# A change to a kernel

A Trainium2 kernel in raw Bass. Each change is traced through the code before it is run; then its result is given, and at the end why.

## The inputs

From the reference program:

~~~python
D_MODEL = 1024
BATCH = 1
SEQ = 512
DEPTH = 1
N_Q_HEADS = 16
N_KV_HEADS = 4
HEAD_DIM = 64
WINDOW = 128
ATTN_BLOCK = 128
ROPE_THETA = 500000.0
ROPE_DIM = HEAD_DIM // 4
HGRN_HEADS = 8
HGRN_DK = 128
HGRN_DV = 128
HGRN_CHUNK = 64
D_FF = 2816
ATTN_WIDTH = N_Q_HEADS * HEAD_DIM
KV_WIDTH = N_KV_HEADS * HEAD_DIM
HGRN_KWIDTH = HGRN_HEADS * HGRN_DK
HGRN_VWIDTH = HGRN_HEADS * HGRN_DV
IN_WIDTHS = (ATTN_WIDTH, KV_WIDTH, KV_WIDTH, HGRN_KWIDTH, HGRN_KWIDTH, HGRN_VWIDTH, HGRN_VWIDTH, D_MODEL, D_MODEL)
D_IN = sum(IN_WIDTHS)
DEEPNORM_ALPHA = (2 * DEPTH) ** 0.25
DEEPNORM_BETA = (8 * DEPTH) ** -0.25
LN_EPS = 1e-5
RMS_EPS = 1e-6
NEG_INF = -1e30
_first_inputs = first_inputs
_narrow_inputs = first_inputs
MIX_WIDTH = D_MODEL // 2
N_BRANCH = 4
EPS = 1e-6
RWKV_HEAD_DIM = 64
RWKV_HEADS = MIX_WIDTH // RWKV_HEAD_DIM
RWKV_DECAY_LORA = 64
RWKV_A_LORA = 64
RWKV_G_LORA = 128
RWKV_DECAY_SCALE = 0.6065306597
RWKV_GN_EPS = 64e-5
GLA_HEADS = 4
GLA_DV = MIX_WIDTH
def setup_inputs(seed=0):
    out = dict(first_inputs(seed))
    for name, value in second_inputs(seed + 1).items():
        if name != "x":
            out[name + "_2"] = value
    for name, value in third_inputs(seed + 2).items():
        if name != "x":
            out[name + "_3"] = value
    return out
def setup_inputs(seed=0):
    import zlib
    import numpy as np
    out = dict(_drawn_inputs(seed))
    spreads = {}
    factors = {'mlstm_i_bias_2': 200.0,
     'gm_ln_g_3': 25.336,
     'gm_ln_b_3': 27.659,
     'gm_b_s_3': 25.994,
     'fox_b_f_3': 46.544,
     'final_norm_g_3': 21.509,
     'ffn_norm_g_3': 3.215,
     'ffn_conv_b_3': 3.1,
     'fox_w_qkvf_3': 8.0,
     'fox_w_o_3': 8.0}
    for name, (base, spread) in spreads.items():
        noise = np.random.default_rng([zlib.crc32(name.encode()), seed]).standard_normal(out[name].shape)
        drawn = base * np.exp(spread * noise) if base else spread * noise
        out[name] = __import__('jax').numpy.asarray(drawn.astype(out[name].dtype))
    for name, factor in factors.items():
        out[name] = (out[name] * factor).astype(out[name].dtype)
    return out
~~~

## The kernel

This version passes the check below. Parts that the changes do not touch are left out, as marked.

~~~python
from contextlib import ExitStack
import math
import numpy as np
import concourse.bass as bass
from concourse import mybir
F32 = mybir.dt.float32
F32R = mybir.dt.float32r
ACT = mybir.ActivationFunctionType
ALU = mybir.AluOpType
AX_X = mybir.AxisListType.X
P = 128
S = 512
TT = S // P
D = 1024
DT = D // P
D_FF = 2816
FT = D_FF // P
CHUNK = 64
NC = S // CHUNK
# ... lines 20 to 84 left out
def room(nc, stack, name, shape, dtype):
    t = stack.enter_context(nc.sbuf_tensor(name, shape, dtype))
    fill = -((4 * math.prod(shape[1:]) + 31) // 32 * 32) % LINE // 4
    if fill:
        stack.enter_context(nc.sbuf_tensor(f"{name}_fill", [P, fill], dtype))
    return t
class Stage:
# ... lines 92 to 105 left out
    def ps(self, name, shape):
        return self.stack.enter_context(self.nc.psum_tensor(f"{self.name}_{name}", shape, F32))
# ... lines 108 to 124 left out
    def wait(self, eng, name, r=0):
        eng.wait_ge(self.sem, r * len(self.names) + self.names.index(name) + 1)
# ... lines 127 to 130 left out
    def done(self, ins, name):
        assert name in self.names
        ins.then_inc(self.sem, 1)
# ... lines 134 to 140 left out
    def wait(self, eng, name, r=0):
        eng.wait_ge(self.sem, self.at(name, r))
    def stands(self, name, r):
        return name in (self.odd if r % 2 else self.even)
    def done(self, ins, name):
        assert name in self.even
        ins.then_inc(self.sem, 1)
# ... lines 148 to 154 left out
        self.nc, self.table, self.column, self.ring = nc, table, column, ring
    def tab(self, name, part=P):
        at, width = TABLE_AT[name]
        return self.table[0:part, at:at + width]
    def col(self, name, i=0, n=1):
        at = COLUMN_AT[name] + i
        return self.column[:, bass.ds(at, n)]
# ... lines 162 to 172 left out
    def wait(self, eng, k):
        if self.ready:
            sem, count = self.ready
            eng.wait_ge(sem, count(k))
class Ring:
    RAW, SLOTS = 2, 3
    LOADED, READY = 4, 2
    def __init__(self, nc, stack):
# ... lines 181 to 185 left out
        self.landed = [stack.enter_context(nc.semaphore(f"w_landed{j}")) for j in range(self.RAW)]
        self.rounded, self.parted, self.used = (stack.enter_context(nc.semaphore(f"w_{n}")) for n in ("rounded", "parted", "used"))
# ... lines 188 to 230 left out
    def rest(self, eng, s):
        if self.mine(s):
            raw, _, lo, value = self.views(s)
            eng.wait_ge(self.rounded, s + 1)
            eng.tensor_tensor(lo, raw, value, ALU.subtract).then_inc(self.parted, 1)
# ... lines 236 to 250 left out
    def products(self, pe, s, out, x, kt, ks, k0=0, start=True, stop=True, fresh=False):
        slot = s % self.SLOTS
        if ks[0] == 0:
            pe.wait_ge(self.parted, s + 1)
        for k in ks:
            if fresh:
                x.wait(pe, k0 + k)
            for n, (w, v) in enumerate(((self.hi, x.hi), (self.hi, x.lo), (self.lo, x.hi))):
                last = pe.matmul(out, w[:, slot, tile_cols(k)], v[:, k0 + k, :], start=start and k == 0 and n == 0,
                                 stop=stop and k == kt - 1 and n == 2)
        if ks[-1] == kt - 1:
            last.then_inc(self.used, 1)
class Ahead:
    def __init__(self, st, c, x, w_d, n, inbox, banks, bias=None):
        self.c, self.x, self.n, self.ring = c, x, n, c.ring
        self.inbox, self.banks, self.bias = inbox, banks, bias or {}
# ... lines 267 to 278 left out
    def tensor(self, pe, r, m, some=None):
        some = range(DT) if some is None else some
        if some[0] == 0:
            self.wait_moved(pe, (r - 1) * self.per + m - len(self.banks) + 1)
        self.ring.products(pe, self.pieces[r, m], self.banks[m % len(self.banks)], self.x, DT, some)
    def tensor_share(self, pe, r, share, shares):
        n = self.per * DT // shares
        for m in range(self.per):
            some = [k for k in range(DT) if share * n <= m * DT + k < (share + 1) * n]
            if some:
                self.tensor(pe, r, m, some=some)
    def move(self, act, r, m):
        act.wait_ge(self.ring.used, self.pieces[r, m] + 1)
        bank = self.banks[m % len(self.banks)]
        if m in self.bias:
            act.activation(self.inbox[m], bank, ACT.Identity, bias=self.bias[m](r)).then_inc(self.moved, 1)
        else:
            act.activation(self.inbox[m], bank, ACT.Copy).then_inc(self.moved, 1)
    def landed(self, eng, r, m=None):
        self.wait_moved(eng, r * self.per if m is None else (r - 1) * self.per + m + 1)
def windowed(c, name, x, w_d, y, box, qb, kb, vb, sinks, next_inputs, following):
    nc = c.nc
    scale, pairs, units, wide = 0.125, DT, 8, 2 * P
    with Stage(nc, name) as st:
# ... lines 303 to 310 left out
        scored, topped, scaled, maxed, sunk, exped, summed, inverted, normed, transposed, copied, weighed, stored, outed, parted = (
# ... lines 312 to 316 left out
        bias = {"q": qb, "k": kb, "v": vb}
# ... lines 318 to 357 left out
        with nc.Block() as block:
# ... lines 359 to 442 left out
            def _(act):
                act.preload_act_table_set("exp_and_others")
                def move(n):
                    tile = tiles[n]
                    act.wait_ge(c.ring.used, pieces[n] + 1)
                    if n < own:
                        to, add = box[:, home[tile], :], bias[tile[0]](tile[1])
                    else:
                        _, to, add = next_inputs[n - own]
                    act.activation(to, pj[:, n % 2, :], ACT.Identity, bias=add).then_inc(moved, 1)
# ... lines 453 to 571 left out
def forgetting(c, name, x, w_d, y, forget, rs, box, following):
    nc = c.nc
    scale, pairs, units = 0.125, DT, 8
    with Stage(nc, name) as st:
# ... lines 576 to 584 left out
        scored, topped, maxed, exped, inverted, normed, transposed, copied, weighed, stored, outed, parted = (
            st.sem(n) for n in ("scored", "topped", "maxed", "exped", "inverted", "normed", "transposed", "copied", "weighed",
# ... lines 587 to 614 left out
        with nc.Block() as block:
# ... lines 616 to 633 left out
            def _(pe):
# ... lines 635 to 682 left out
                for U in range(last):
# ... lines 684 to 688 left out
                    pe.wait_ge(normed, U + 1)
# ... lines 690 to 712 left out
            def _(act):
                act.preload_act_table_set("exp_and_others")
                def place(p):
# ... lines 716 to 719 left out
                    for h in range(2):
                        act.activation(vz[:, p % 2, h, :, halves[h]], turned[:, :, halves[h]], ACT.Copy).then_inc(v_ready, 1)
# ... lines 722 to 728 left out
                def norms(U):
                    n = blocks(U) * P
                    act.wait_ge(inverted, U + 1)
                    act.activation(prob[:, U % 2, 0:n], prob[:, U % 2, 0:n], ACT.Copy, scale=rinv[:, U:U + 1]).then_inc(normed, 1)
                def copies(U):
# ... lines 734 to 737 left out
                    act.activation(probT[:, U % 4, 0:n], tr[:, slot(U // units, U % units + 1), 0:n], ACT.Copy).then_inc(copied, 1)
                def store(p):
# ... lines 740 to 742 left out
                    act.activation(out[:, :], o[:, :], ACT.Copy).then_inc(stored, 1)
                for h in range(2):
                    act.activation(qz[halves[h], 0, h, :], box[halves[h], 0, :], ACT.Copy).then_inc(q_ready, 1)
# ... lines 746 to 762 left out
            def _(dve):
# ... lines 764 to 779 left out
                def maxima(U):
# ... lines 781 to 784 left out
                    dve.tensor_scalar(nmax[:, U:U + 1], top[:, U:U + 1], -scale, None, ALU.mult).then_inc(maxed, 1)
# ... lines 786 to 829 left out
    q(act.activation(u, u, ACT.Exp, scale=-1.0))
    return act.activation(u, u, ACT.Ln, bias=1.0)
def causal_conv(dve, q, out, pad, taps, weight, bias, done=None):
# ... lines 833 to 843 left out
    def done(self, ins, name):
        ins.then_inc(self.sems[name], 1)
    def wait(self, eng, name, r, i=None):
        i = self.per[name] - 1 if i is None else i
        eng.wait_ge(self.sems[name], r * self.per[name] + i + 1)
def rwkv(c, st, banks, b, block, x, w_d, up_d, y, lora, keep, kept, spare, gate_d, part_out, pad, following):
    st.sb("pad_held", [P, 3, S + 1])
    up = st.sb("up", [P, 4, 3, P])
    rkv = st.sb("rkv", [P, 3, S])
    ld, g, gp, aa, kn, tmp, gg, rhat, ahat, winv, wfull, bhat, khat = (
# ... lines 854 to 858 left out
    landed, achain, chain, pre, stowed = (st.sem(n) for n in ("landed", "achain", "chain", "pre", "stowed"))
    steps = LEVELS - 1
    ev = Events(st, lora_up=1, gates=1, kshifted=1, squared=1, normed=1, decays=1, exps=1, clamped=1, rooted=1, hats=1,
# ... lines 862 to 865 left out
                meaned=1, centred=1, csquared=1, varied=1, croot=1, scaled=1, affine=1, stored=1)
    ring, gate_left = c.ring, st.sem("gate_left")
    ahead = Ahead(st, c, x, w_d, 4, [pad[:, n, 1:] for n in range(3)], [b[7][:, :]])
    beside = {}
    for p in range(4):
        beside[p, 0] = ring.add(gate_d[p, 0])
        if p < 3:
            ahead.add(p + 1, 0, w_d[p + 1, :, 0, :])
        beside[p, 1] = ring.add(gate_d[p, 1])
# ... lines 875 to 881 stand in the diff
        return b[n][:, :].rearrange(by_tile, t=TT)
    def inner(k, n):
# ... lines 884 to 893 left out
    def _(sp):
        sp.dma_start(up[:, :, :, :], up_d.rearrange("r p n f -> p r n f")).then_inc(landed, 16)
        sp.dma_start(kept, keep).then_inc(stowed, 16)
        ring.load_from(sp, ring.base)
# ... lines 898 to 919 stand in the diff
                for n in range(2):
                    for h in range(2):
# ... lines 922 to 951 left out
                ev.done(last, "side_made")
            def turn(src, done):
# ... lines 954 to 959 stand in the diff
                    ev.wait(pe, f"updated{k}", p, i)
                    ev.done(blocks(k, 0, level[i % 2], tri), f"part{k}")
# ... lines 962 to 987 left out
            for k in range(2):
                ev.wait(pe, f"updated{k}", p)
                for h in range(2):
                    for swap in range(2):
                        for t in (2 * k, 2 * k + 1):
                            for out, r_, rows in ((0, ta, heads[swap]), (1, tnv, heads[1 - swap])):
# ... lines 994 to 999 stand in the diff
                for h in range(2):
# ... lines 1001 to 1004 left out
            for n in range(NC - 1):
# ... lines 1006 to 1021 left out
            for n in range(1, NC - 1):
# ... lines 1023 to 1025 left out
                if n <= TT:
                    t = n - 1
                    for h in range(2):
                        for m in range(2):
                            rows = heads[m]
# ... lines 1031 to 1039 stand in the diff
                    n = slot - h
                    if not 0 < n < NC:
                        continue
                    if n == NC - 1 and h == 0:
                        ev.wait(pe, "state", p)
# ... lines 1045 to 1055 stand in the diff
        q = InOrder(act, achain)
        act.wait_ge(pre, 1)
        act.activation(lora[0:64, 1, :], lora[0:64, 1, :], ACT.Tanh).then_inc(pre, 1)
        act.activation(lora[:, 2, :], lora[:, 2, :], ACT.Sigmoid).then_inc(pre, 1)
# ... lines 1060 to 1078 stand in the diff
            ev.done(act.activation(gp[:, :], gp[:, :], ACT.Exp), "exps")
            ev.wait(act, "clamped", p)
            q(act.activation(tmp[:, :], tmp[:, :], ACT.Ln))
            ev.done(act.activation(tmp[:, :], tmp[:, :], ACT.Exp, scale=-0.5), "rooted")
# ... lines 1083 to 1085 left out
            if not last_round:
                ring.round(act, beside[p, 0] + 4)
            ev.wait(act, "turned", p)
            q.free(act.activation(v[:, :, :], bank(4), ACT.Copy))
            ev.done(act.activation(ta[:, :, :], bank(5), ACT.Copy), "tcopied")
            for i in range(steps):
                for k in range(2):
                    ev.wait(act, f"part{k}", p, i)
                    ev.done(act.activation(of(k, part), inner(k, 0), ACT.Copy), f"lpart{k}")
                if i == 0:
                    ev.wait(act, "bturned", p)
                    ev.done(act.activation(bt[:, :, :], bank(6), ACT.Copy), "bcopied")
                if i == 1:
                    ev.wait(act, "kturned", p)
                    q.free(act.activation(kt[:, :, :], bank(6), ACT.Copy))
# ... lines 1101 to 1109 left out
            ev.done(act.activation(ta[:, :, :], bank(0), ACT.Copy, scale=-1.0), "ta_here")
            if not last_round:
                ahead.move(act, p + 1, 2)
                ring.round(act, beside[p, 0] + 7)
            ev.wait(act, "mixed", p)
            ev.done(act.activation(by_chunk(kn)[:, 1, :, :], b[3][:, 0:S // 2].rearrange("p (t f) -> p t f", t=TT), ACT.Copy),
                    "gathered1")
# ... lines 1117 to 1123 stand in the diff
            ev.done(act.activation(kn[:, :], kn[:, :], ACT.Identity, scale=c.col("gn_g", p), bias=c.col("gn_b", p)), "affine")
        each_round(4, body)
    @block.vector
    def _(dve):
        q = InOrder(dve, chain)
        for n in (1, 2):
            q(dve.tensor_tensor(tmp[:, 1:S], lora[:, n, 0:S - 1], lora[:, n, 1:S], ALU.subtract))
# ... lines 1131 to 1134 left out
            else:
                last.then_inc(pre, 1)
        q(dve.memset(pad[:, :, 0:1], 0.0))
        q.free(dve.memset(gt[:, :, :], 0.0))
        ring.rest_first(dve)
# ... lines 1140 to 1146 stand in the diff
                    ev.done(last, done)
# ... lines 1148 to 1161 stand in the diff
            q(dve.scalar_tensor_tensor(rkv[:, 1, :], ld[:, :], 1.0, rkv[:, 1, :], ALU.add, ALU.mult))
            ev.wait(dve, "exps", p)
            q.free(dve.tensor_tensor(rhat[:, :], rkv[:, 0, :], wfull[:, :], ALU.mult))
            q.free(dve.tensor_tensor(khat[:, :], rkv[:, 1, :], winv[:, :], ALU.mult))
            ev.wait(dve, "rooted", p)
            q(dve.tensor_tensor(kn[:, :], kn[:, :], tmp[:, :], ALU.mult))
            q.free(dve.tensor_tensor(ahat[:, :], kn[:, :], gp[:, :], ALU.mult))
            q(dve.tensor_tensor(bhat[:, :], aa[:, :], winv[:, :], ALU.mult))
            q.free(dve.tensor_tensor(bhat[:, :], bhat[:, :], kn[:, :], ALU.mult))
            ev.done(dve.scalar_tensor_tensor(tmp[:, :], rkv[:, 0, :], c.col("r_k", p), rkv[:, 1, :], ALU.mult, ALU.mult), "hats")
            if first:
                dve.wait_ge(stowed, 16)
            for k in range(2):
                ev.wait(dve, "mt_made", p, k)
                q.free(dve.tensor_tensor(of(k, mt), inner(k, 0), wide("own_strict"), ALU.mult))
                q(dve.tensor_tensor(of(k, tri), inner(k, 1), wide("level0_turned"), ALU.mult))
                q.free(dve.tensor_tensor(of(k, inv), of(k, mt), wide("level0"), ALU.mult))
# ... lines 1179 to 1182 left out
            ev.done(dve.tensor_tensor(aa[:, :], rkv[:, 2, :], b[6][:, :], ALU.mult), "bonused")
# ... lines 1184 to 1188 left out
                        "sided")
            for i in range(steps):
                if i < steps - 1:
                    for k in range(2):
                        ev.done(dve.tensor_tensor(of(k, level[(i + 1) % 2]), of(k, mt), wide(f"level{i + 2}"), ALU.mult), f"level{k}")
                if i == 0 or not last_round and i in (1, 2, 4):
                    ring.rest(dve, beside[p, 0] + (3, 4, 5, None, 6)[i])
                for k in range(2):
                    ev.wait(dve, f"tp{k}", p, i)
                    ev.wait(dve, f"updated{k}", p, i)
                    if i < steps - 1:
# ... lines 1200 to 1232 left out
                    ev.done(dve.tensor_tensor(by_chunk(rhat), by_chunk(rhat), first_half(0).rearrange("p n (t f) -> p n t f", t=TT),
                                              ALU.add), "rfolded")
# ... lines 1235 to 1242 stand in the diff
            ev.wait(dve, "affine", p)
            q(dve.tensor_tensor(kn[:, :], kn[:, :], aa[:, :], ALU.add))
            q(dve.tensor_tensor(kn[:, :], kn[:, :], gg[:, :], ALU.mult))
            q(dve.tensor_copy(y.hi[:, p, :], kn[:, :]))
            ev.done(dve.tensor_tensor(y.lo[:, p, :], kn[:, :], y.value[:, p, :], ALU.subtract), "stored")
        each_round(4, body)
# ... lines 1249 to 1251 left out
class Flow:
    BANKS = 6
    def __init__(self, c, st, on_pool=False):
        self.c, self.st, self.ring, self.on_pool = c, st, c.ring, on_pool
        self.acc, self.stat = st.ps("acc", [P, self.BANKS, S]), st.ps("stat", [P, 2, S])
        self.done = st.sem("done")
        self.achain, self.dchain = st.sem("achain"), st.sem("dchain")
        self.tiles, self.bank, self.holder = 0, 0, [0] * self.BANKS
    def rest(self, dve, s):
        if not self.on_pool:
            self.ring.rest(dve, s)
# ... lines 1263 to 1274 left out
        self.first, self.n = flow.tiles, len(tiles)
# ... lines 1276 to 1291 left out
    def tensor(self, pe, after=None):
        seen = set()
        def piece(s, t, p, ks):
            if ks[0] == 0 and p.start and p.bank == 0 and self.freed[t]:
                pe.wait_ge(self.flow.done, self.freed[t])
            fresh = (id(p.x), p.k0 + ks[0]) not in seen
            self.flow.ring.products(pe, s, self.acc(t, p.bank), p.x, p.kt, ks, p.k0, p.start, p.stop, fresh)
            seen.update((id(p.x), p.k0 + k) for k in ks)
        head = self.pieces[:self.together]
        if self.together > 1:
            for k in range(head[0][2].kt):
                for s, t, p in head:
                    piece(s, t, p, [k])
        for n, (s, t, p) in enumerate(self.pieces):
            if n >= self.together or self.together == 1:
                piece(s, t, p, range(p.kt))
            if after and n in after:
                after[n](pe)
# ... lines 1310 to 1343 left out
class ConvGLU(Linear):
# ... lines 1345 to 1352 left out
    def tap(self, act, t, side):
# ... lines 1354 to 1358 left out
        act.activation(out[:, i, :], self.pad[:, 2 * i + side, 0:S], ACT.Identity, scale=w(0, t), bias=b(t)).then_inc(self.tapped, 1)
# ... lines 1360 to 1408 left out
class Centred(Linear):
    def __init__(self, flow, name, w_d, src, kt, x, alpha, total, squares, sq, landed=None):
        super().__init__(flow, name, [row_pieces(0, src, w_d[t], kt) for t in range(DT)])
        self.landed = landed
        self.x, self.alpha, self.total, self.squares, self.sq = x, alpha, total, squares, sq
        self.squared, self.summed = self.sem("squared"), self.sem("summed")
    def act_epilogue(self, act, t):
# ... lines 1416 to 1418 left out
        act.activation(self.sq[:, t % 2, :] if t else self.squares[:, :], self.x[:, t, :], ACT.Square).then_inc(self.squared, 1)
    def dve_epilogue(self, dve, q, t):
        x = self.x
        self.wait_made(dve, t)
        if self.landed:
            dve.wait_ge(self.landed[t], 16)
        self.finish(dve.scalar_tensor_tensor(x[:, t, :], x[:, t, :], self.alpha, self.acc(t), ALU.mult, ALU.add))
        dve.wait_ge(self.flow.done, self.first + t + 1)
        if 0 < t < DT - 1:
            q(dve.tensor_tensor(self.total[:, :], x[:, 0, :] if t == 1 else self.total[:, :], x[:, t, :], ALU.add))
            dve.wait_ge(self.squared, t + 1)
# ... lines 1430 to 1432 left out
class LayerNorm:
    def __init__(self, flow, name, before, x, rs, small, g, b, pair=None, sq=None):
        self.flow, self.name, self.before, self.x, self.pair, self.rs, self.small = flow, name, before, x, pair, rs, small
        self.g, self.b, self.sq = g, b, sq
        self.first = flow.tiles
# ... lines 1438 to 1440 left out
        self.stated, self.msq, self.varied, self.rooted, self.centred, self.scaled, self.normed, self.hid, self.squared, self.summed = (
            flow.st.sem(f"{name}_{n}") for n in
            ("stated", "msq", "varied", "rooted", "centred", "scaled", "normed", "hid", "squared", "summed"))
    def tensor(self, pe):
        f, before, ones = self.flow, self.before, self.flow.c.tab("ones")
        pe.wait_ge(before.summed, DT - 2)
        pe.matmul(f.stat[:, 0, :], ones, before.total[:, :], start=True, stop=False)
        pe.matmul(f.stat[:, 1, :], ones, before.squares[:, :], start=True, stop=False)
        pe.wait_ge(f.done, before.first + DT)
        pe.matmul(f.stat[:, 0, :], ones, self.x[:, DT - 1, :], start=False, stop=True)
        pe.wait_ge(before.squared, DT)
        pe.matmul(f.stat[:, 1, :], ones, before.sq[:, (DT - 1) % 2, :], start=False, stop=True).then_inc(self.stated, 1)
    def tensor_squares(self, pe, root):
        pe.wait_ge(self.varied, 1)
        for k in range(DT):
            pe.wait_ge(self.squared, k + 1)
            last = pe.matmul(self.flow.stat[:, 1, :], self.flow.c.tab("ones"), self.sq[:, k % 2, :], start=k == 0, stop=k == DT - 1)
            last.then_inc(root.stated if k == DT - 1 else self.summed, 1)
    def scalar(self, act, q):
# ... lines 1460 to 1462 left out
        act.activation(self.small[:, :], f.stat[:, 0, :], ACT.Square, scale=1.0 / D).then_inc(self.msq, 1)
        act.wait_ge(self.varied, 1)
        q(act.activation(self.rs[:, :], self.rs[:, :], ACT.Ln))
        act.activation(self.rs[:, :], self.rs[:, :], ACT.Exp, scale=-0.5).then_inc(self.rooted, 1)
        for k in range(DT + 1):
            if k < DT:
                act.wait_ge(self.scaled, k + 1)
                act.activation(x[:, k, :], x[:, k, :], ACT.Identity, scale=self.g(k), bias=self.b(k)).then_inc(self.normed, 1)
            if k:
                act.wait_ge(self.normed, k)
                if self.pair is not None:
                    act.activation(self.pair.hi[:, k - 1, :], x[:, k - 1, :], ACT.Copy).then_inc(self.hid, 1)
                else:
                    if k >= 3:
                        act.wait_ge(self.summed, k - 2)
                    act.activation(self.sq[:, (k - 1) % 2, :], x[:, k - 1, :], ACT.Square).then_inc(self.squared, 1)
    def vector(self, dve, q):
# ... lines 1480 to 1483 left out
        dve.tensor_tensor(self.rs[:, :], self.rs[:, :], self.small[:, :], ALU.subtract).then_inc(self.varied, 1)
        ahead, behind = 3, 2
        for k in range(DT + ahead + behind):
            if k < DT:
                dve.scalar_tensor_tensor(x[:, k, :], f.stat[:, 0, :], -1.0 / D, x[:, k, :], ALU.mult, ALU.add).then_inc(self.centred, 1)
            j = k - ahead
            if 0 <= j < DT:
                if j == 0:
                    dve.wait_ge(self.rooted, 1)
                dve.wait_ge(self.centred, j + 1)
# ... lines 1494 to 1496 left out
    def rest(self, dve, k):
        dve.wait_ge(self.hid, k + 1)
        dve.tensor_tensor(self.pair.lo[:, k, :], self.x[:, k, :], self.pair.value[:, k, :],
                          ALU.subtract).then_inc(self.flow.done, 1)
class Residual(Linear):
    def __init__(self, flow, name, w_d, src, kt, x, squares, sq, g=None, pair=None, gf=None, squares_f=None, landed=None):
        super().__init__(flow, name, [row_pieces(0, src, w_d[t], kt) for t in range(DT)])
        self.landed = landed
        self.x, self.squares, self.sq, self.g, self.pair, self.gf, self.squares_f = x, squares, sq, g, pair, gf, squares_f
        self.made, self.hid, self.squared, self.summed = (self.sem(n) for n in ("made", "hid", "squared", "summed"))
# ... lines 1507 to 1509 left out
    def act_epilogue(self, act, t):
        self.wait_sum(act, t)
        if self.pair is not None:
            act.activation(self.pair.hi[:, t, :], self.x[:, t, :], ACT.Copy, scale=self.g(t)).then_inc(self.hid, 1)
        for n, out in enumerate([self.squares, self.squares_f][:self.per]):
# ... lines 1515 to 1521 left out
            act.activation(out, self.x[:, t, :], ACT.Square, scale=self.gf(t) if n else 1.0).then_inc(self.squared, 1)
    def dve_epilogue(self, dve, q, t):
        x = self.x
        self.wait_made(dve, t)
        if self.landed:
            dve.wait_ge(self.landed[t], 16)
# ... lines 1528 to 1548 left out
    def __init__(self, flow, name, before, squares, rs, count, width=D, bank=0):
        self.flow, self.before, self.squares, self.rs, self.count, self.width = flow, before, squares, rs, count, width
        self.bank = bank
        self.stated, self.varied, self.rooted = (flow.st.sem(f"{name}_{n}") for n in ("stated", "varied", "rooted"))
    def tensor(self, pe):
        f = self.flow
        pe.wait_ge(self.before.summed, self.count)
        pe.matmul(f.stat[:, 0, :], f.c.tab("ones"), self.squares[:, :], start=True, stop=True).then_inc(self.stated, 1)
# ... lines 1557 to 1567 left out
        self.flow, self.before, self.r1, self.rs = flow, before, r1, rs
        self.stated, self.varied, self.rooted, self.ready = (
            flow.st.sem(f"{name}_{n}") for n in ("stated", "varied", "rooted", "ready"))
    def tensor(self, pe):
        f = self.flow
        pe.wait_ge(self.before.summed, 2 * (DT - 1))
        pe.matmul(f.stat[:, 0, :], f.c.tab("ones"), self.before.squares[:, :], start=True, stop=True)
        pe.matmul(f.stat[:, 1, :], f.c.tab("ones"), self.before.squares_f[:, :], start=True, stop=True).then_inc(self.stated, 1)
# ... lines 1576 to 1592 left out
class Normalise:
    def __init__(self, flow, name, x, n, rs, g, pair, tmp):
        self.flow, self.x, self.n, self.rs, self.g, self.pair, self.tmp = flow, x, n, rs, g, pair, tmp
        self.first = flow.tiles
# ... lines 1597 to 1603 left out
    def rest(self, dve, k):
        dve.wait_ge(self.hid, k + 1)
        dve.scalar_tensor_tensor(self.pair.lo[:, k, :], self.tmp[:, k % 2, :], self.g(k), self.pair.value[:, k, :], ALU.mult,
                                 ALU.subtract).then_inc(self.flow.done, 1)
# ... lines 1608 to 1618 left out
        self.rs, self.out, self.tmp, self.func, self.made = rs, out, tmp, func, self.sem("made")
# ... lines 1620 to 1648 left out
        self.x, self.landed, self.pair = x, landed, pair
# ... lines 1650 to 1661 left out
        self.first, self.s0, self.banks, self.freed = flow.tiles, flow.ring.taken, [], []
# ... lines 1663 to 1684 left out
        first = self.flow.stat[:, 1, :].rearrange("p (t f) -> p t f", t=TT)[:, :, 0:1]
        dve.tensor_copy(self.column[:, :, :], first).then_inc(self.placed, 1)
    def tensor(self, pe, after=None):
        f, ring = self.flow, self.flow.ring
        for r in range(self.CHUNKS):
            for j in range(self.PIECES):
                s = self.s0 + self.PIECES * r + j
                slot, end = s % ring.SLOTS, j == self.PIECES - 1
                pe.wait_ge(ring.parted, s + 1)
                for t in range(TT):
                    if j == 0 and self.freed[TT * r + t]:
                        pe.wait_ge(f.done, self.freed[TT * r + t])
                    for k in range(2):
                        if r == 0 and t == 0:
                            self.x.wait(pe, 2 * j + k)
                        for n, (a_, w_) in enumerate(((self.x.hi, ring.hi), (self.x.lo, ring.hi), (self.x.hi, ring.lo))):
                            last = pe.matmul(self.acc(r, t), a_[:, 2 * j + k, tile_cols(t)], w_[:, slot, k * S:(k + 1) * S],
                                             start=j == 0 and k == 0 and n == 0, stop=end and k == 1 and n == 2)
                    if end and t < TT - 1:
                        last.then_inc(self.made, 1)
                last.then_inc(ring.used, 1)
                if after and (r, j) in after:
                    after[r, j](pe)
# ... lines 1708 to 1733 left out
class Mixing:
# ... lines 1735 to 1737 left out
        self.flow, self.x, self.rs, self.tmp, self.v, self.rows, self.u, self.ws, self.bs = flow, x, rs, tmp, v, rows, u, ws, bs
        self.wsum, self.shift, self.mean, self.rstd, self.mixed, self.pair = wsum, shift, mean, rstd, mixed, pair
        st = flow.st
        self.n = self.GROUPS * self.PER
        self.first, self.s0 = flow.tiles, flow.ring.taken
        self.u_done, self.done = [], []
# ... lines 1744 to 1761 left out
        self.landed, self.varied, self.rooted, self.ready, self.masked, self.summed, self.made, self.gated, self.hid, self.ready_too = (
            st.sem(f"{name}_{n}") for n in
            ("landed", "varied", "rooted", "ready", "masked", "summed", "made", "gated", "hid", "ready_too"))
# ... lines 1765 to 1788 left out
    def tensor(self, pe):
        f = self.flow
        for step in range(self.n + self.LAG):
            if step < self.n:
                if self.u_freed[step]:
                    pe.wait_ge(f.done, self.u_freed[step])
                f.ring.products(pe, self.s0 + step, self.u_acc(step), self.x, DT, range(DT))
            m = step - self.LAG
            if m < 0:
                continue
            if self.freed[m]:
                pe.wait_ge(f.done, self.freed[m])
            for t in range(TT):
                if m == 0:
                    pe.wait_ge(*((self.ready, t + 1) if t < 2 else (self.ready_too, t - 1)))
                last = pe.matmul(self.acc(m)[:, tile_cols(t)], self.v[:, m, t, :], self.group(self.ws, m // self.PER),
                                 start=True, stop=True)
            last.then_inc(self.made, 1)
# ... lines 1807 to 1825 left out
    def rest(self, dve, m):
        dve.wait_ge(self.hid, m + 1)
        dve.tensor_tensor(self.pair.lo[:, m, :], self.mixed[:, m % 2, :], self.pair.value[:, m, :],
                          ALU.subtract).then_inc(self.flow.done, 1)
# ... lines 1830 to 1871 left out
        self.squared, self.summed = flow.st.sem(f"{name}_squared"), flow.st.sem(f"{name}_summed")
# ... lines 1873 to 1886 left out
        self.rs, self.out, self.row, self.neg, self.bias = rs, out, row, neg, bias
# ... lines 1888 to 1891 left out
        act.activation(row, row, ACT.Identity, bias=self.bias).then_inc(self.biased, 1)
# ... lines 1893 to 1895 left out
        q(act.activation(row, row, ACT.Exp, scale=-1.0))
        act.activation(row, row, ACT.Ln, bias=1.0).then_inc(self.soft, 1)
# ... lines 1898 to 1913 left out
class Side:
    def __init__(self, c, st, banks, on_pool=False):
        self.c, self.st, self.banks, self.ring, self.on_pool = c, st, banks, c.ring, on_pool
# ... lines 1917 to 1922 left out
    def input(self, x, source, out, bias=None):
# ... lines 1924 to 1928 left out
    def sigmoid(self, x, w_d, out, bias=0.0):
# ... lines 1930 to 1933 left out
    def gate_of(self, x, w_d, bias=0.0):
# ... lines 1935 to 1955 left out
    def tensor(self, pe, steps):
        for _ in range(steps):
            if self.at_step == len(self.pieces):
                return
            s = self.at_step
            _, x, _, kt, _, _ = self.pieces[s]
            k, out = self.step, self.banks[s % 2]
            if k == 0 and s >= 2:
                pe.wait_ge(*self.free[s - 2])
            self.ring.products(pe, self.base + s, out, x, kt, [k], fresh=True)
            self.step += 1
            if self.step == kt:
                self.at_step, self.step = s + 1, 0
# ... lines 1969 to 1971 left out
    def rest(self, dve, s):
        if not self.on_pool:
            self.ring.rest(dve, self.base + s)
# ... lines 1975 to 2009 left out
class Branch:
    HEADS = 4
    def __init__(self, side, name, low, y):
        self.side, self.c, self.name, self.low, self.y = side, side.c, name, low, y
        self.inputs, self.beside = [], []
# ... lines 2015 to 2019 left out
        first, last = self.beside[h]
        return sum(kt for _, _, _, kt, _, _ in self.side.pieces[first:last])
class Lanes:
# ... lines 2023 to 2033 left out
        self.pre, self.u, self.one = pre, soft, one
# ... lines 2035 to 2046 left out
    def scalar(self, act, q, b):
        c, pre, u = self.c, self.pre, self.u
# ... lines 2049 to 2058 left out
    def vector(self, dve, q):
        pre, u, one = self.pre, self.u, self.one
# ... lines 2061 to 2094 left out
class Chunked(Branch):
# ... lines 2096 to 2109 left out
    def stops(self, h, n):
        some = [21 * min(n, 56) // 56] + [7 * min(n, 56) // 56] * 3
# ... lines 2112 to 2254 left out
        self.pre, self.fup = sb("pre", [P, S]), sb("fup", [P, 2, P])
# ... lines 2256 to 2291 left out
class Hgrn(Chunked):
    HEADS, LOG, RATE = 8, ACT.Ln, 1.0
# ... lines 2294 to 2442 left out
class Ssd(Branch):
# ... lines 2444 to 2456 left out
    def tensor(self, pe, b):
        c, side, steps, conv, e, xz, lanes = self.c, self.side, self.steps, self.conv, self.e, self.xz, self.lanes
        for i in range(self.HEADS):
            n = self.steps_beside(i)
            x_at, b_at, c_at = self.place(i)
            pe.wait_ge(self.picked, 2 * (i + 1))
            if i:
                steps.wait(pe, "stored", i - 1)
            for h in range(2):
                last = pe.matmul(b[4 + h][:, :], self.pick[:, h, :], lanes.cs[:, :], start=True, stop=True)
            steps.done(last, "rows")
            pe.wait_ge(self.activated, i + 1)
            for t in range(TT):
                last = pe.transpose(b[0][:, tile_cols(t)], conv[:, x_at, tile_cols(t)], c.tab("ident"))
            if i % 2 == 0:
                for j in range(TT):
                    last = pe.matmul(self.scores(b, j), conv[:, b_at, tile_cols(j)], conv[:, c_at, j * P:S], start=True, stop=True)
            steps.done(last, "turned")
            side.tensor(pe, n * 60 // 100)
            pe.wait_ge(self.expd, 8 * i + 8)
            for h in range(2):
                for j in range(TT):
                    pe.wait_ge(self.weighted, 8 * i + 4 * h + j + 1)
                    last = pe.matmul(b[5][:, j * P:S], xz[:, h, j, :], e[j][:, h, :],
                                     start=h == 0 and j == 0, stop=h == 1 and j == TT - 1)
            steps.done(last, "mixed")
            side.tensor(pe, n - n * 60 // 100)
# ... lines 2484 to 2530 left out
    def vector(self, dve, q, b):
# ... lines 2532 to 2534 left out
        for i in range(self.HEADS):
# ... lines 2536 to 2549 left out
            ahead = len(self.inputs[i + 1]) if i < self.HEADS - 1 else 0
# ... lines 2551 to 2608 left out
    first = len(side.pieces)
# ... lines 2610 to 2716 left out
def first_ffn(c, a, x, xn, hidden, gate, sums, box, following):
    nc = c.nc
    with Stage(nc, "s1") as st:
        f = Flow(c, st)
        x_landed, landed = [st.sem(f"x_landed{n}") for n in range(4)], st.sem("landed")
        given, normed = xn.view(), xn.view()
# ... lines 2723 to 2727 left out
        first = Inputs(f, "att0", [a["att_w"][n] for n in range(4)], normed, [box[:, m, :] for m in range(4)], biases, together=3)
        ring = c.ring
# ... lines 2730 to 2777 left out
def second_ffn(c, a, x, xn, y_h, part, gates, merged, hidden, gate, sums, low, pad, following):
    nc = c.nc
    with Stage(nc, "s2") as st:
        f = Flow(c, st)
        normed2, normed = xn.view(), xn.view()
# ... lines 2783 to 2792 left out
        first = Inputs(f, "rw0", [a["rw_w"][0, :, m, :] for m in range(3)], normed, [pad[:, m, 1:] for m in range(3)])
# ... lines 2794 to 2845 left out
        self.wsum, self.shift, self.r1 = sb("wsum", [P, 2, S]), sb("shift", [P, 2 * DT, P]), sb("r1", [P, S])
# ... lines 2847 to 2854 left out
        col = lambda name, at=0: (lambda k: c.col(name, at + k))
# ... lines 2856 to 2879 left out
        first = Inputs(f, "fox0", [a["fox_w"][0, :, m, :] for m in range(3)], raw5, [box[:, m, :] for m in range(3)], rs=rs)
        ring = c.ring
# ... lines 2882 to 3010 left out
def build(nc, a, out_d):
    with ExitStack() as keep:
# ... lines 3013 to 3016 left out
        keep.enter_context(nc.sbuf_tensor("first_fill", [P, 8], F32))
        table, column = sb("table", [P, TABLE_WIDTH]), sb("column", [P, COLUMN_WIDTH])
        ring = Ring(nc, keep)
# ... lines 3020 to 3111 left out
def lay_out(i):
# ... lines 3113 to 3121 left out
    col = {}
# ... lines 3123 to 3125 left out
        col[n] = columns(i[n][0])
# ... lines 3127 to 3155 left out
    mu = i["rwkv_mu_2"][0]
# ... lines 3157 to 3159 left out
        col[n] = columns(i[key][0].reshape(-1))
# ... lines 3161 to 3239 left out
~~~

## The check

Each version is built for the chip and then run in the instruction-level simulator with its race detector on. The run must end, and the outputs must be finite and agree with the reference within bounds. A version can fail by a data race, a semaphore race, a deadlock, NaN or inf, wrong values, a read of memory that it has not written, or a refusal by the build. The simulator fills memory that was never written with NaN and refuses most reads of bytes that still belong to an earlier tile.

## Change 1, to the kernel above

~~~diff
--- before.py
+++ after.py
@@ -875,7 +875,7 @@
         for m in (1, 2) if p < 3 else ():
             ahead.add(p + 1, m, w_d[p + 1, :, m, :])
     ring.follow(following)
-    making, fetch = {1: (1, 0), 2: (1, 1), 4: (2, 0)}, {0: 0, 2: 1}
+    making, fetch = {2: (1, 1), 4: (2, 0)}, {0: 0, 2: 1}
     by_tile = "p (t f) -> p t f"
     heads = [slice(64 * h, 64 * h + 64) for h in range(2)]
     def bank(n):
@@ -898,22 +898,20 @@
         sp.wait_ge(stowed, 16)
     @block.tensor
     def _(pe):
-        def body(p, first, last_round):
-            if first:
-                ring.products(pe, beside[p, 0], b[2][:, :], x, DT, range(DT))
-                pe.wait_ge(landed, 16)
-                pe.wait_ge(pre, 3)
+        def lora_up(p):
             for n, out in enumerate((0, 4, 6)):
                 last = pe.matmul(b[out][:, :], up[:, p, n, :], lora[:, 1 if n < 2 else 2, :], start=True, stop=True)
             ev.done(last, "lora_up")
-            if not first:
-                ring.products(pe, beside[p, 0], b[2][:, :], x, DT, range(DT))
+        def body(p, first, last_round):
+            if first:
+                ring.products(pe, beside[p, 0], b[5][:, :], x, DT, range(DT))
+                pe.wait_ge(landed, 16)
+                pe.wait_ge(pre, 3)
+                lora_up(p)
+            ev.wait(pe, "squared", p)
+            ev.done(pe.matmul(b[1][:, :], c.tab("head_ones"), tmp[:, :], start=True, stop=True), "normed")
             if not last_round:
-                ahead.tensor(pe, p + 1, 0, some=range(5))
-            ev.wait(pe, "squared", p)
-            ev.done(pe.matmul(b[5][:, :], c.tab("head_ones"), tmp[:, :], start=True, stop=True), "normed")
-            if not last_round:
-                ahead.tensor(pe, p + 1, 0, some=range(5, DT))
+                ahead.tensor(pe, p + 1, 0)
             ring.products(pe, beside[p, 1], b[3][:, :], x, DT, range(DT))
             ev.wait(pe, "hats", p)
             def pair(out, t, l, r_):
@@ -954,6 +952,8 @@
                 for t in range(TT):
                     last = pe.transpose(b[6][:, tile_cols(t)], src[:, tile_cols(t)], c.tab("ident"))
                 ev.done(last, done)
+            if not last_round:
+                ahead.tensor(pe, p + 1, 1, some=range(DT // 2))
             for i in range(steps):
                 for k in range(2):
                     ev.wait(pe, f"level{k}", p, i)
@@ -994,6 +994,8 @@
                                 last = pe.matmul(bank(out)[rows, t, heads[h]], inv[rows, h, t, :], r_[rows, t, heads[h]],
                                                  start=True, stop=True)
             ev.done(last, "ta_made")
+            if not last_round:
+                ahead.tensor(pe, p + 1, 2, some=range(DT // 2, DT // 2 + 2))
             ev.wait(pe, "ta_here", p)
             for n in range(1, NC - 1):
                 rows, t, at = heads[n % 2], n // 2, (n - 1) // 2 * CHUNK
@@ -1031,9 +1033,8 @@
                             out = b[2 + m][heads[h], t * CHUNK:(t + 1) * CHUNK]
                             pe.matmul(out, tnv[rows, t, heads[h]], rb[rows, h, t, :], start=t == 0, stop=False, skip_group_check=True)
                             pe.matmul(out, v[rows, t, heads[h]], rk[rows, h, t, :], start=False, stop=False, skip_group_check=True)
-                if 2 <= n and not last_round:
-                    if n < NC - 2:
-                        ahead.tensor(pe, p + 1, 2, some=range(DT // 2 + n - 2, DT // 2 + n - 1))
+                if n in (4, 5) and not last_round:
+                    ahead.tensor(pe, p + 1, 2, some=range(DT // 2 + n - 2, DT // 2 + n - 1))
             ev.wait(pe, "rfolded", p)
             for slot in range(1, NC + 1):
                 for h in range(2):
@@ -1045,11 +1046,17 @@
                     last = pe.matmul(b[2 + n % 2][heads[h], n // 2 * CHUNK:(n // 2 + 1) * CHUNK], before(n)[heads[h], :],
                                      rhat[heads[h], n * CHUNK:(n + 1) * CHUNK], start=False, stop=n == NC - 1, skip_group_check=True)
             ev.done(last, "mixed")
+            if not last_round:
+                lora_up(p + 1)
             ev.wait(pe, "gathered0", p)
             ev.wait(pe, "gathered1", p)
-            ev.done(pe.matmul(b[0][:, :], c.tab("head_ones"), kn[:, :], start=True, stop=True), "meaned")
+            ev.done(pe.matmul(b[2][:, :], c.tab("head_ones"), kn[:, :], start=True, stop=True), "meaned")
+            if not last_round:
+                ring.products(pe, beside[p + 1, 0], b[5][:, :], x, DT, range(DT // 2))
             ev.wait(pe, "csquared", p)
-            ev.done(pe.matmul(b[1][:, :], c.tab("head_ones"), tmp[:, :], start=True, stop=True), "varied")
+            ev.done(pe.matmul(b[3][:, :], c.tab("head_ones"), tmp[:, :], start=True, stop=True), "varied")
+            if not last_round:
+                ring.products(pe, beside[p + 1, 0], b[5][:, :], x, DT, range(DT // 2, DT))
         each_round(4, body)
     @block.scalar
     def _(act):
@@ -1060,19 +1067,19 @@
         ring.round_first(act)
         def gate(p, m):
             act.wait_ge(ring.used, beside[p, m] + 1)
-            act.activation(part_out[:, bass.ds(2 * p + m, 1), :].rearrange("p o t -> p (o t)"), b[2 + m][:, :],
+            act.activation(part_out[:, bass.ds(2 * p + m, 1), :].rearrange("p o t -> p (o t)"), b[5 - 2 * m][:, :],
                            ACT.Copy).then_inc(gate_left, 1)
         def body(p, first, last_round):
             if not first:
                 ev.wait(act, "stored", p - 1)
+            ev.wait(act, "kshifted", p)
+            q(act.activation(kn[:, :], rkv[:, 1, :], ACT.Copy, scale=c.col("k_k", p)))
+            ev.done(act.activation(tmp[:, :], kn[:, :], ACT.Square), "squared")
             ev.wait(act, "lora_up", p)
             q.free(act.activation(ld[:, :], b[0][:, :], ACT.Sigmoid, bias=c.col("w0", p)))
             q.free(act.activation(aa[:, :], b[4][:, :], ACT.Sigmoid, bias=c.col("a0", p)))
             ev.done(act.activation(gg[:, :], b[6][:, :], ACT.Copy), "gates")
             act.preload_act_table_set("natural_log_exp_and_others")
-            ev.wait(act, "kshifted", p)
-            q(act.activation(kn[:, :], rkv[:, 1, :], ACT.Copy, scale=c.col("k_k", p)))
-            ev.done(act.activation(tmp[:, :], kn[:, :], ACT.Square), "squared")
             ev.wait(act, "decays", p)
             q.free(act.activation(wfull[:, :], g[:, :], ACT.Exp))
             q.free(act.activation(winv[:, :], g[:, :], ACT.Exp, scale=-1.0))
@@ -1117,7 +1124,7 @@
             ev.wait(act, "centred", p)
             ev.done(act.activation(tmp[:, :], kn[:, :], ACT.Square), "csquared")
             ev.wait(act, "varied", p)
-            q(act.activation(g[:, :], b[1][:, :], ACT.Copy, scale=1.0 / 64, bias=64e-5))
+            q(act.activation(g[:, :], b[3][:, :], ACT.Copy, scale=1.0 / 64, bias=64e-5))
             q(act.activation(g[:, :], g[:, :], ACT.Ln))
             ev.done(act.activation(g[:, :], g[:, :], ACT.Exp, scale=-0.5), "croot")
             ev.wait(act, "scaled", p)
@@ -1140,7 +1147,7 @@
         def wide(name_, h=2, t=2):
             return c.tab(name_).rearrange("p (o i f) -> p o i f", o=1, i=1).broadcast_to([P, h, t, CHUNK])
         def body(p, first, last_round):
-            def shift(n, mu, done=None):
+            def shift(n, mu, done=None, p=p):
                 q(dve.tensor_tensor(rkv[:, n, :], pad[:, n, 0:S], pad[:, n, 1:S + 1], ALU.subtract))
                 last = dve.scalar_tensor_tensor(rkv[:, n, :], rkv[:, n, :], c.col(mu, p), pad[:, n, 1:S + 1], ALU.mult, ALU.add)
                 if done:
@@ -1148,14 +1155,15 @@
                 else:
                     q.free(last)
             ahead.landed(dve, p)
-            shift(1, "k_mu", "kshifted")
+            if first:
+                shift(1, "k_mu", "kshifted")
             ev.wait(dve, "gates", p)
             q(dve.tensor_scalar(ld[:, :], ld[:, :], -DECAY_SCALE, None, ALU.mult))
             q(dve.tensor_tensor_scan(g[:, :], c.tab("restart"), ld[:, :], 0.0, ALU.mult, ALU.add))
             ev.done(dve.tensor_tensor(gp[:, :], g[:, :], ld[:, :], ALU.subtract), "decays")
             shift(0, "r_mu")
             ev.wait(dve, "normed", p)
-            ev.done(dve.tensor_scalar(tmp[:, :], b[5][:, :], 1e-24, None, ALU.max), "clamped")
+            ev.done(dve.tensor_scalar(tmp[:, :], b[1][:, :], 1e-24, None, ALU.max), "clamped")
             shift(2, "v_mu")
             ev.wait(dve, "decays", p)
             q(dve.tensor_scalar(ld[:, :], aa[:, :], 1.0, c.col("k_a", p), ALU.subtract, ALU.mult))
@@ -1235,8 +1243,10 @@
             ev.wait(dve, "mixed", p)
             ev.done(dve.tensor_copy(by_chunk(kn)[:, 0, :, :], b[2][:, 0:S // 2].rearrange("p (t f) -> p t f", t=TT)), "gathered0")
             ev.wait(dve, "meaned", p)
-            ev.done(dve.scalar_tensor_tensor(kn[:, :], b[0][:, :], -1.0 / 64, kn[:, :], ALU.mult, ALU.add), "centred")
+            ev.done(dve.scalar_tensor_tensor(kn[:, :], b[2][:, :], -1.0 / 64, kn[:, :], ALU.mult, ALU.add), "centred")
             if not last_round:
+                ahead.landed(dve, p + 1, 1)
+                shift(1, "k_mu", "kshifted", p + 1)
                 ring.rest(dve, beside[p, 0] + 7)
             ev.wait(dve, "croot", p)
             ev.done(dve.tensor_tensor(kn[:, :], kn[:, :], g[:, :], ALU.mult), "scaled")
~~~

### Trace

1. The diff, in order.
   - `making` loses the entry `1: (1, 0)`; `fetch` stays `{0: 0, 2: 1}`.
   - PE: the lora products (banks 0, 4, 6) become `lora_up(p)`. In round 0 they follow the gate-0 product, which moves from b[2] to b[5]. "normed" moves from b[5] to b[1]. `ahead` tile 0 is issued whole after it.
   - PE: `ahead.tensor(pe, p + 1, 1, some=range(DT // 2))` now stands before `for i in range(steps)`.
   - PE: k 4 and 5 of tile 2 move to just after "ta_made"; only n = 4 and 5 issue k 6 and 7.
   - PE tail: `lora_up(p + 1)` after "mixed"; "meaned" goes to b[2], "varied" to b[3]; the next gate-0 product goes to b[5] in two halves.
   - ACT: `gate` reads `b[5 - 2 * m]`, the "squared" group precedes "lora_up", and "varied" is read from b[3].
   - DVE: "clamped" reads b[1], "centred" reads b[2], and the k shift for p+1 is issued at the end of round p.

2. Ring numbering. With s = `beside[p, 0]`, the adds give s gate 0, s+1 ahead tile 0, s+2 gate 1, s+3 and s+4 ahead tiles 1 and 2, s+5 the next gate 0. Does the new PE order still finish pieces in this order? s completes at the previous tail (or in round 0's `first` branch), then come s+1, s+2, s+3 and s+4, with s+5 in the tail. `used` therefore still rises in piece order.

3. k ranges. Tile 2 gets its first half through `making[4] = (2, 0)`, then `range(4, 6)`, then n=4 gives `range(6, 7)` and n=5 gives `range(7, 8)`. Eight k, with `last.then_inc(used)` on k=7. Tile 1 gets 0..3 before the loop and `making[2] = (1, 1)` for the second half. The code that consumes `making` is left out, but these keys complete both tiles.

4. Can the tail product of s+5 wait for ever on `parted`? DVE runs `ring.rest(dve, beside[p, 0] + (3, 4, 5, None, 6)[i])`, so s+5 is rested at i=2, long before the tail. That wait is met. Rest +7 follows "centred", which needs only "meaned", issued before the s+5 product.

5. Tail handshakes. "meaned" into b[2] follows the wait on "gathered0", DVE's read of b[2]. "varied" into b[3] follows "gathered1", ACT's read of b[3]. "centred" reads b[2] after "meaned". Both reuses are ordered by semaphores.

6. The moved k shift. Who writes `pad[:, 1]` before it? `ahead.landed(dve, p + 1, 1)` waits for moved >= p*3 + 2, the move of tile 1 of round p+1. Its `mu` column takes the new argument p+1. ACT reads `rkv[:, 1, :]` for p+1 only after "kshifted"; ACT also waits for "stored" p before it overwrites `kn`. "kshifted" is signalled once by round 0's `first` call and once in each later tail: four increments for four waits.

7. The bank wait of the product placed before the loop. `tensor` has `self.wait_moved(pe, (r - 1) * self.per + m - len(self.banks) + 1)`. `Ahead` gets the single bank `[b[7][:, :]]`. Three tiles are moved per round (`inbox` n in range(3), and `add` for m = 0, 1, 2). For p = 0, r = 1, m = 1 the count is 0 + 1 - 1 + 1 = 1. `some[0]` is 0, so the wait is taken. PE thus stands, before loop trip i=0, until ACT has moved tile 0 out of b[7]. Tile 0 needs this, since it occupies the same bank.

8. Where does ACT move tile 0? The printed body has only `ahead.move(act, p + 1, 2)`, after "ta_here". Tiles 0 and 1 are moved in lines left out. The table `fetch = {0: 0, 2: 1}` maps exactly 0 to tile 0 and 2 to tile 1. Its keys pair with `making`: before the change, tile 1 started at i=1, after key 0 fetches tile 0; it ends at i=2, where key 2 fetches tile 1; tile 2 starts at i=4. The move of tile 1 cannot precede `making[2]`, because `move` waits for `used`, so that move cannot stand before the i loop. The reading that fits is `ahead.move` under `fetch[i]` in ACT's loop, in lines 1101 to 1109. Those lines are not visible, so this is an inference.

9. Run both queues for p=0 under that reading. ACT's loop begins `for k in range(2): ev.wait(act, f"part{k}", p, i)`, contiguous with the `for`. With i=0 it waits for part0 and part1 before anything in lines 1101 to 1109. PE signals these only by `ev.done(blocks(k, 0, level[i % 2], tri), f"part{k}")` inside its own loop, which now stands behind the wait for moved >= 1. ACT cannot reach move 0 without part0, and PE cannot issue part0 without move 0. Before the change PE passed trip 0 first and took the wait at i=1, so no cycle existed.

10. Could some earlier ACT line move tile 0? Lines 1083 to 1085 are three hidden lines before `ring.round(act, beside[p, 0] + 4)`. The two gate reads and the rounding of +3 need a place and could fill them. If tile 0 were moved there, `fetch`'s key 0 would have no use that fits. The escape remains possible but unlikely.

11. The other wait of the moved product: `pe.wait_ge(self.parted, s + 1)`, here piece s+3. DVE rests +3 at its i=0, before its waits on "tp" and "updated", so this wait alone closes no visible cycle.

12. Bank 5. Gate 0 now stays in b[5] until ACT copies it, and `bank(5)` later receives the transposes that "tcopied" reads. Is the copy ordered ahead of them? `gate_left` counts the copies, but PE's wait on it would be in lines 922 to 951, left out. Nothing is charged here. Banks 4 and 6 under `lora_up(p + 1)` likewise lean on hidden reads of the state banks; the "ta_here" wait covers bank 0's ACT copy, and PE's wait on "rfolded" covers DVE's later read of bank 0.

13. Weighing. The tail moves, the k shift and the ring order hold on the printed lines. The early start of tile 1 needs the move of tile 0 out of the only bank, and `fetch` places that move behind the first "part" results, which PE would issue later. This cycle is independent of timing and would arise in round 0. Forecast: PE and ACT wait on each other and the kernel deadlocks. The doubt is the unseen place of the move and the unseen guard of b[5].

Verdict before the run: it deadlocks (chance of passing: 27 in 100).

### Result

The version deadlocked.

~~~text
DeadlockException: Deadlock detected!
simulate(): machine quiescent with 12 timeline(s) still parked — deadlock:
  Core 0: ACT waits for PE, PE waits for ACT.
  Core 0: ACT is stuck at I-14507 (Activation, kernel.py:1101): rw_part0 (Sem220) is 0 and must be >= 1. PE I-12025 (Matmult, kernel.py:928) would add 1, but comes 21 instructions after I-12003, where PE is stuck; 19 more instructions would add to it.
  Core 0: PE is stuck at I-12003 (EventSemaphore, just before kernel.py:259): rw_moved (Sem254) is 0 and must be >= 1. ACT I-14513 (Activation, kernel.py:296) would add 1, but comes 3 instructions after I-14507, where ACT is stuck; 8 more instructions would add to it.
  Core 0: PL is stuck at I-17922 (EventSemaphore, just before kernel.py:249): w_parted (Sem103) is 230 and must be >= 245. DVE I-14890 (TensorTensor, kernel
~~~

## Trying a fix

Step 9 found this fault. ACT at I-14507 waits for `rw_part0` 1; PE at I-12003 waits for `rw_moved` 1. The parked PE matmul is 21 instructions on, ACT's move of tile 0 is 3 on, so neither comes. Tile 1 must again start at trip 1.

~~~diff
--- before.py
+++ after.py
@@ -876,5 +876,5 @@
             ahead.add(p + 1, m, w_d[p + 1, :, m, :])
     ring.follow(following)
-    making, fetch = {2: (1, 1), 4: (2, 0)}, {0: 0, 2: 1}
+    making, fetch = {1: (1, 0), 2: (1, 1), 4: (2, 0)}, {0: 0, 2: 1}
     by_tile = "p (t f) -> p t f"
     heads = [slice(64 * h, 64 * h + 64) for h in range(2)]
@@ -953,6 +953,4 @@
                     last = pe.transpose(b[6][:, tile_cols(t)], src[:, tile_cols(t)], c.tab("ident"))
                 ev.done(last, done)
-            if not last_round:
-                ahead.tensor(pe, p + 1, 1, some=range(DT // 2))
             for i in range(steps):
                 for k in range(2):
~~~

PE issues the trip 0 part products before it asks for the move of tile 0, so ACT can reach that move. Tile 1 still gets all eight k once, and the piece order stays. The rest of the change is kept. The risk is a fault hidden behind the stop: the gate product in b[5] and `lora_up(p + 1)` in banks 4 and 6 rest on reads in left-out lines. The printed handshakes hold, so passing is more likely than not. Chance of passing: 72 in 100.

The patched version passed the check.

The run confirms that the cycle is gone and that nothing behind it fails the check; the patched version was not run on a chip. The patch cures the fault and gives up only the early first half of tile 1. "Tile 1 must again start at trip 1" is too strong: ACT could instead copy tile 0 before its loop, since its products precede gate 1. That the product of key 1 is issued in trip 1, after PE's trip 0 part products, is inferred from the table, since the lines that use `making` are left out.

## Why change 1 failed

The rule comes from the code and the message: each queue issues in program order, so two queues stop for good when each awaited increment lies behind the other queue's wait. Before the change, key 1 of `making` kept the wait for the emptied `b[7]` behind the trip 0 products that ACT needed first. The parked PL wait on `w_parted` is likely a consequence.

A chip would hang too (not run). The Trainium skill's page on debugging hangs names an unsatisfiable set of semaphore waits as a usual cause.

The trace in hindsight. The forecast was right, and step 9 decided it, on the count from step 7. Steps 8 and 9 placed the move of tile 0 by inference from `fetch`, since the ACT lines were left out; the message bears out its place after the wait for "part0". It also closes step 10's escape: the awaited move and the 8 others make up all nine moves of three rounds, so no earlier ACT line moves tile 0. Step 12 left open the guards for `b[5]` and for the lora banks 4 and 6. The patched version leaves those uses alone and passes, so the simulator finds no fault there.

To carry over. When a product into a PSUM bank that another engine must first empty is moved ahead of a loop, compute its bank-free count and check that the other engine's freeing copy does not stand behind a wait that this loop must satisfy.
